# A change to a kernel

A Trainium2 kernel in Tile. Each change is traced through the code before it is run; then its result is given, and at the end why.

## The inputs

From the reference program:

~~~python
D_MODEL = 1024
BATCH = 1
SEQ = 512
DEPTH = 1
DEC_BATCH = 1
DEC_SEQ = 512
PAST_LEN = 128
PLE_DIM = 256
M_HEADS = 4
M_QK = 128
M_V = 256
M_CHUNK = 64
M_CONV = 5
A_HEADS = 8
A_NOPE = 128
A_ROPE = 64
A_V = 128
Q_LORA = 256
KV_LORA = 256
ROPE_THETA = 10000.0
Q_BLOCK = 128
D_FF = -(-(8 * D_MODEL) // (3 * 256)) * 256
EPS = 1e-6
M_QK_W = 2 * M_HEADS * M_QK
M_V_W = M_HEADS * M_V
M_GATE_W = 4 * M_HEADS
MERGE_W = 2 * D_MODEL
IN_SIZES = (M_QK_W, M_V_W, M_V_W, M_GATE_W, Q_LORA, KV_LORA, A_ROPE, MERGE_W)
IN_W = M_QK_W + 2 * M_V_W + M_GATE_W + Q_LORA + KV_LORA + A_ROPE + MERGE_W
kernel_name = "hybrid_mlstm_mla_encoder"
_drawn_inputs = setup_inputs
def setup_inputs(seed: int = 0) -> dict:
    key = jax.random.key(seed)
    ks = jax.random.split(key, 32)
    def nrm(k, shape, scale):
        return jax.random.normal(k, shape, jnp.float32) * scale
    def gain(k, shape):
        return 1.0 + 0.05 * jax.random.normal(k, shape, jnp.float32)
    i_bias = nrm(ks[10], (DEPTH, 2 * M_HEADS), 0.1)
    f_bias = 3.0 + nrm(ks[11], (DEPTH, 2 * M_HEADS), 0.5)
    return {
        "x_prompt": nrm(ks[0], (BATCH, SEQ, D_MODEL), 1.0),
        "x_sample": nrm(ks[1], (DEC_BATCH, DEC_SEQ, D_MODEL), 1.0),
        "p_prompt": nrm(ks[2], (DEPTH, BATCH, SEQ, PLE_DIM), 1.0),
        "p_sample": nrm(ks[3], (DEPTH, DEC_BATCH, DEC_SEQ, PLE_DIM), 1.0),
        "g_mix": gain(ks[4], (DEPTH, D_MODEL)),
        "w_in": nrm(ks[5], (DEPTH, D_MODEL, IN_W), D_MODEL ** -0.5),
        "b_gate": jnp.concatenate([i_bias, f_bias], axis=-1),
        "conv_w": nrm(ks[6], (DEPTH, M_CONV, M_QK_W), M_CONV ** -0.5),
        "g_mhead": gain(ks[7], (DEPTH, M_V_W)),
        "w_mo": nrm(ks[8], (DEPTH, M_V_W, D_MODEL), M_V_W ** -0.5),
        "g_q": gain(ks[9], (DEPTH, Q_LORA)),
        "w_uq": nrm(ks[12], (DEPTH, Q_LORA, A_HEADS * (A_NOPE + A_ROPE)), Q_LORA ** -0.5),
        "g_kv": gain(ks[13], (DEPTH, KV_LORA)),
        "w_ukv": nrm(ks[14], (DEPTH, KV_LORA, A_HEADS * (A_NOPE + A_V)), KV_LORA ** -0.5),
        "w_ao": nrm(ks[15], (DEPTH, A_HEADS * A_V, D_MODEL), (A_HEADS * A_V) ** -0.5),
        "w_out": nrm(ks[16], (DEPTH, D_MODEL, D_MODEL), D_MODEL ** -0.5),
        "g_ffn": gain(ks[17], (DEPTH, D_MODEL)),
        "w_gate": nrm(ks[18], (DEPTH, D_MODEL, D_FF), D_MODEL ** -0.5),
        "w_up": nrm(ks[19], (DEPTH, D_MODEL, D_FF), D_MODEL ** -0.5),
        "w_down": nrm(ks[20], (DEPTH, D_FF, D_MODEL), D_FF ** -0.5),
        "w_ple": nrm(ks[21], (DEPTH, PLE_DIM, D_MODEL), PLE_DIM ** -0.5),
        "w_ple_gate": nrm(ks[22], (DEPTH, D_MODEL, D_MODEL), D_MODEL ** -0.5),
        "g_final": gain(ks[23], (D_MODEL,)),
    }
def setup_inputs(seed=0):
    import zlib
    import numpy as np
    out = dict(_drawn_inputs(seed))
    spreads = {}
    factors = {'g_mhead': 17.293, 'g_q': 8.0, 'g_kv': 8.0, 'g_ffn': 6.006}
    for name, (base, spread) in spreads.items():
        noise = np.random.default_rng([zlib.crc32(name.encode()), seed]).standard_normal(out[name].shape)
        drawn = base * np.exp(spread * noise) if base else spread * noise
        out[name] = __import__('jax').numpy.asarray(drawn.astype(out[name].dtype))
    for name, factor in factors.items():
        out[name] = (out[name] * factor).astype(out[name].dtype)
    return out
~~~

## The kernel

This version passes the check below. Parts that the changes do not touch are left out, as marked.

~~~python
from contextlib import ExitStack
import concourse.bass as bass
import concourse.tile as tile
from concourse import mybir
from concourse._compat import with_exitstack
F32 = mybir.dt.float32
F32R = mybir.dt.float32r
I32 = mybir.dt.int32
AF = mybir.ActivationFunctionType
ALU = mybir.AluOpType
PSUM = bass.MemoryType.PSUM
DRAM = bass.MemoryType.DRAM
P = 128
T = 512
NB = T // P
G = 2
# ... lines 17 to 19 left out
AH = 8
# ... lines 21 to 54 left out
def encoder_kernel(ctx: ExitStack, tc: tile.TileContext, a):
# ... lines 56 to 69 left out
    V, S, E, GP = (Engine(e) for e in (nc.vector, nc.scalar, nc.tensor, nc.gpsimd))
    cp = ctx.enter_context(tc.tile_pool(name="const", bufs=1))
    sm = ctx.enter_context(tc.tile_pool(name="sm", bufs=1))
    dr = ctx.enter_context(tc.tile_pool(name="dr", bufs=1, space=DRAM))
# ... lines 74 to 86 left out
    WP = Slots("WP", wst=2, whi=2, wlo=2)
# ... lines 88 to 114 left out
    GP.tensor_copy(out=onesr, in_=one.to_broadcast([P, P]))
    ones = onesr.bitcast(F32)
    first = cp.tile([P, 1], F32, name="first")
    S.activation(out=first, in_=one, func=AF.Copy, scale=one)
    rcol = [cp.tile([P, 2 * NB], F32, name=f"rcol{g}") for g in range(G)]
    hg = cp.tile([P, 8], F32, name="hg")
    V.tensor_scalar(out=hg, in0=cols[:, 24:32], scalar1=0.5, scalar2=None, op0=ALU.mult)
    def lo_of(out, src, hi, e=V):
        e.tensor_tensor(out=out, in0=src, in1=hi.bitcast(F32), op=ALU.subtract)
    def split(src, sl, tag, n, e=V):
        hi = sl(tag, n + "h", F32R)
        S.copy(hi, src)
        lo = sl(tag, n + "l", F32R)
        lo_of(lo, src, hi, e)
        return hi, lo
    def weight(src):
        n = src.shape[-1]
        st = WP("wst", "wst", F32, (P, 1024))
        nc.sync.dma_start(st[:, :n], src)
        hi = WP("whi", "whi", F32R, (P, 1024))
        S.copy(hi[:, :n], st[:, :n])
        lo = WP("wlo", "wlo", F32R, (P, 1024))
        lo_of(lo[:, :n], st[:, :n], hi[:, :n])
        return hi, lo
    last_mm = [None]
    def proj1(w, x, nk=KD, off=0, bn="mm", tok=slice(0, T), mid=None):
        whi, wlo = w
        bk = bank(bn)[:, tok]
# ... lines 143 to 158 left out
        V.tensor_scalar(out=v, in0=src, scalar1=scale, scalar2=EPS, op0=ALU.mult, op1=ALU.add)
        sh = tl("ri", I32)
        V.tensor_scalar(out=sh, in0=v.bitcast(I32), scalar1=1, scalar2=None, op0=ALU.logical_shift_right)
        y0 = tl("ry", I32) if w == 8 else sh
        V.tensor_scalar(out=y0, in0=sh, scalar1=-1, scalar2=MAGIC, op0=ALU.mult, op1=ALU.add)
        y = y0.bitcast(F32)
        t = tl("rt")
        V.tensor_tensor(out=t, in0=y, in1=y, op=ALU.mult)
        V.tensor_tensor(out=t, in0=t, in1=v, op=ALU.mult)
        t2 = tl("ru")
        V.scalar_tensor_tensor(out=t2, in0=t, scalar=-10.0 / 3, in1=t, op0=ALU.add, op1=ALU.mult)
        y1 = tl("rx") if w == 8 else y
        V.scalar_tensor_tensor(out=y1, in0=t2, scalar=5.0, in1=y, op0=ALU.add, op1=ALU.mult)
        t = tl("rt")
        V.tensor_tensor(out=t, in0=y1, in1=y1, op=ALU.mult)
        V.scalar_tensor_tensor(out=t, in0=t, scalar=-27.0 / 1024, in1=v, op0=ALU.mult, op1=ALU.mult)
        y2 = tl("rw") if w == 8 else t2
        V.scalar_tensor_tensor(out=y2, in0=t, scalar=0.5625, in1=y1, op0=ALU.add, op1=ALU.mult)
# ... lines 177 to 186 left out
        V.tensor_copy(out=rh, in_=r)
        rl = sm.tile([P, 8], F32, name=nm("rl"), tag="rl", bufs=2)[:, 0 : 2 * nb]
        V.tensor_tensor(out=rl, in0=r, in1=rh.bitcast(F32), op=ALU.subtract)
# ... lines 190 to 218 left out
        def add(self, src, keep=False, tok=slice(0, T)):
# ... lines 220 to 228 left out
        hi = sl(tag, n + "h", F32R)
        S.activation(out=hi, in_=src, func=AF.Copy, scale=gcol)
        lo = sl(tag, n + "l", F32R)
        V.scalar_tensor_tensor(out=lo, in0=src, scalar=gcol, in1=hi.bitcast(F32), op0=ALU.mult, op1=ALU.subtract)
        return hi, lo
    LAT = Slots("LAT", "right", raw=8)
    H = Slots("H", h=32, rs=2)
# ... lines 236 to 249 left out
    def raw(bk, sl=LAT):
# ... lines 251 to 256 left out
    wst, wq = (WP("wst", "wst", F32, (P, 1024)) for _ in range(2))
    half = [slice(0, T), slice(T, 2 * T)]
# ... lines 259 to 269 left out
    for _ in range(WARM):
# ... lines 271 to 274 left out
        (hi, lo), c, st_ = parts[i], half[n], (wst, wq)[i]
        S.copy(hi[:, c], st_[:, c])
        lo_of(lo[:, c], st_[:, c], hi[:, c])
    def slices(bks, g, i, *ks):
        for k in ks:
# ... lines 280 to 284 left out
            E.matmul(bk, wlo[:, c], hi, start=False, stop=k == KD - 1)
# ... lines 286 to 322 left out
    def hproj(w, g, out, bk=None):
        V.tensor_tensor(out=out, in0=rs1[g], in1=proj1(w, h[g]) if bk is None else bk, op=ALU.mult)
        return out
    gsd = [dr.tile([64, T], F32, name=f"gsd{g}") for g in range(G)]
    rid = [dr.tile([16, T], F32, name=f"rid{i}") for i in range(2)]
    lfd = dr.tile([16, T], F32, name="lfd")
    for g in range(G):
        s = EV("ch", "gsb")
        V.tensor_tensor(out=s, in0=early["gate", g], in1=rs1[g], op=ALU.mult)
        S.activation(out=s, in_=s, func=AF.Identity, bias=col("b_gate"))
# ... lines 333 to 336 left out
        nc.sync.dma_start(gsd[g], s[0:64])
# ... lines 338 to 345 left out
    GP.memset(aug, 0.0)
    GP.memset(aug[:, 0, :, 0:1], 1.0)
    masks = []
    for d in range(2):
        m = MC.pool.tile([P, P], F32, name=f"mask{d}")
        nc.sync.dma_start(m, a["mask"][d])
        masks.append(m)
    def row(n):
# ... lines 354 to 358 left out
    V.scalar_tensor_tensor(out=u, in0=lf, scalar=-1.0, in1=lf, op0=ALU.mult, op1=ALU.min)
    S.activation(out=u, in_=u, func=AF.Exp)
    V.tensor_scalar(out=z, in0=u, scalar1=2.0, scalar2=None, op0=ALU.add)
    V.reciprocal(out=z, in_=z)
    V.tensor_tensor(out=z, in0=u, in1=z, op=ALU.mult)
    V.tensor_tensor(out=u, in0=z, in1=z, op=ALU.mult)
    V.tensor_scalar(out=q, in0=u, scalar1=1.0 / 17, scalar2=None, op0=ALU.mult)
    for n in (15, 13, 11, 9, 7, 5, 3):
        V.scalar_tensor_tensor(out=q, in0=q, scalar=1.0 / n, in1=u, op0=ALU.add, op1=ALU.mult)
    V.scalar_tensor_tensor(out=q, in0=q, scalar=1.0, in1=z, op0=ALU.add, op1=ALU.mult)
    V.tensor_scalar(out=lf, in0=lf, scalar1=0.0, scalar2=None, op0=ALU.min)
    V.scalar_tensor_tensor(out=lf, in0=q, scalar=-2.0, in1=lf, op0=ALU.mult, op1=ALU.add)
    nc.sync.dma_start(lfd.rearrange("r (c t) -> (r c) t", c=8), lf)
    ri_n = row("rin")
    rf_n = row("rfn")
    for t, r in ((ri_n, rid[0]), (rf_n, lfd)):
        GP.memset(t, 0.0)
# ... lines 376 to 378 left out
        V.tensor_copy(out=dst[0:32], in_=src[0:32])
        V.tensor_copy(out=dst[32:64], in_=src[32:64, ::-1])
    ri = row("ri")
    rf = row("rf")
    flip(rf, rf_n)
    flip(ri, ri_n)
    b = row("b")
    rmask = row("rm")
    GP.memset(rmask, 1.0)
    GP.memset(rmask.rearrange("p (a b) -> p a b", a=NB)[:, :, 0:1], 0.0)
    V.tensor_tensor_scan(out=b, data0=rmask, data1=rf, initial=0.0, op0=ALU.mult, op1=ALU.add)
    A = [row(f"A{d}") for d in range(NB)]
    V.tensor_tensor(out=A[0], in0=ri, in1=b, op=ALU.subtract)
    M = row("M")
    mprev = sm.tile([64, 4], F32, name="mprev")
    GP.memset(mprev, 0.0)
    for i in range(NB):
        c = slice(i * P, (i + 1) * P)
# ... lines 397 to 402 left out
    for d in range(1, NB):
        GP.tensor_copy(out=A[d][:, (NB - d) * P : T], in_=A[0][:, (NB - d) * P : T])
# ... lines 405 to 413 left out
    em = row("em")
    V.tensor_tensor(out=em, in0=b, in1=M, op=ALU.add)
    S.activation(out=em, in_=em, func=AF.Exp, scale=-1.0)
    V.tensor_scalar(out=M, in0=M, scalar1=-1.0, scalar2=None, op0=ALU.mult)
    Mn = row("Mn")
    flip(Mn, M)
    nc.sync.dma_start(nmd, Mn)
    for d in range(NB + 1):
        src = A[d] if d < NB else em
        fl = row("fl")
        flip(fl, src)
        tp = bank("tpc")
        for j in range(NB):
            E.transpose(tp[:, j * 64 : (j + 1) * 64], fl[:, j * P : (j + 1) * P], ident[0:64, 0:64])
# ... lines 428 to 430 left out
    M1 = Slots("M1", qk=8, tr=4, to=4, va=4, S=8)
    R.close()
    M2 = Slots("M2", w=1, ph=2, pl=2, hm=2)
    hzd = [[dr.tile([P, T], F32, name=f"hzd{g}_{c}") for c in range(8)] for g in range(G)]
    mst = [None] * MH
    def mlstm_proj(hd):
        qk = [[None, None] for _ in range(G)]
        for qi, nme in enumerate(["q", "k"]):
            w = w8(f"{nme}{hd}")
            ch = 4 * qi + hd
            for g in range(G):
# ... lines 442 to 453 left out
                qk[g][qi] = split(acc, M1, "qk", nme)
        va = []
        wv = [w8(f"v{2 * hd + c}") for c in range(2)]
        for g in range(G):
            v2 = [M1("va", "va", F32R, (P, NB, 258)) for _ in range(2)]
            for i in range(2):
                GP.tensor_copy(out=v2[i][:, :, 256:258], in_=aug[:, i])
            bks = [bank(), bank()]
            for i in range(NB):
                out = bks[i // 2][:, 256 * (i % 2) : 256 * (i % 2) + 256]
                tb = slice(i * P, (i + 1) * P)
                for k in range(KD):
                    whi, wlo = wv[k // 4]
                    n = slice(256 * (k % 4), 256 * (k % 4) + 256)
                    hi, lo = h[g][k]
                    E.matmul(out, hi[:, tb], whi[:, n], start=k == 0, stop=False)
                    E.matmul(out, lo[:, tb], whi[:, n], start=False, stop=False)
                    E.matmul(out, hi[:, tb], wlo[:, n], start=False, stop=k == KD - 1)
            for i in range(NB):
# ... lines 473 to 476 left out
                V.scalar_tensor_tensor(
                    out=lo_, in0=src, scalar=sc, in1=hi_.bitcast(F32), op0=ALU.mult, op1=ALU.subtract
                )
            va.append(v2)
        sts = []
        for g in range(G):
            (qh, ql), (kh, kl) = qk[g]
            st = []
            for j in range(NB):
                c = slice(j * P, (j + 1) * P)
                bk = bank("sT")
                E.matmul(bk, kh[:, c], qh, start=True, stop=False)
                E.matmul(bk, kh[:, c], ql, start=False, stop=False)
                E.matmul(bk, kl[:, c], qh, start=False, stop=True)
                s = M1("S", "st")
                S.activation(out=s, in_=bk, func=AF.Copy, scale=0.25 * P**-0.5)
                st.append(s)
            sts.append(st)
        to = [[None] * 2 for _ in range(G)]
        for c in range(2):
            w = w8(f"o{2 * hd + c}")
            for g in range(G):
                to[g][c] = hproj(w, g, M1("to", "to"))
                S.activation(out=to[g][c], in_=to[g][c], func=AF.Tanh, scale=0.5)
                hc = hg[:, 2 * hd + c : 2 * hd + c + 1]
                S.activation(out=to[g][c], in_=to[g][c], func=AF.Identity, scale=hc, bias=hc)
        mst[hd] = (sts, va, to)
    def mlstm_chain(hd, g):
        sts, va, to = mst[hd]
        st = sts[g]
# ... lines 507 to 510 left out
        for d in range(2):
# ... lines 512 to 515 left out
            GP.tensor_tensor(
# ... lines 517 to 523 left out
            for j in range(NB):
# ... lines 525 to 534 left out
                cc = slice(offs[j] * P, (offs[j] + len(blocks)) * P)
                V.tensor_tensor(out=w[:, cc], in0=w[:, cc], in1=st[j][:, lo_i * P : hi_i * P], op=ALU.mult)
            S.copy(phi, w)
            lo_of(plo, w, phi)
            for i in range(NB):
# ... lines 540 to 542 left out
                for j in js:
                    n = offs[j] + (i - j if d == 0 else i)
                    pc = slice(n * P, (n + 1) * P)
# ... lines 546 to 548 left out
                for n, (l, r) in enumerate(terms):
                    E.matmul(bk, l, r, start=n == 0, stop=n == len(terms) - 1)
# ... lines 551 to 565 left out
        rs = rsqrt(ssq, NB, 1.0 / 256)
        for i in range(NB):
            V.tensor_scalar(out=hm[:, i, :], in0=hm[:, i, :], scalar1=rs[:, i : i + 1], scalar2=None, op0=ALU.mult)
        for c in range(2):
            tp = bank("ht")
            for i in range(NB):
                E.transpose(tp[:, i * P : (i + 1) * P], hm[:, i, c * P : (c + 1) * P], ident)
            zt = EV("ch", "hz")
            V.tensor_tensor(out=zt, in0=to[g][c], in1=tp, op=ALU.mult)
            nc.sync.dma_start(hzd[g][2 * hd + c], zt)
    def lat_norms():
        pairs = [(n, gn, g) for n, gn in (("ckv", "g_kv"), ("cq", "g_q")) for g in range(G)]
        pc = bank("ssc")
        for j, (n, gn, g) in enumerate(pairs):
            sq = [M1("tr", "sq") for _ in range(2)]
            for i in range(2):
                S.activation(out=sq[i], in_=early[f"{n}{i}", g], func=AF.Square)
            GP.tensor_tensor(out=sq[0], in0=sq[0], in1=sq[1], op=ALU.add)
            sumsq(pc[:, 8 * j : 8 * j + 8], sq[:1])
        ro = sm.tile([P, 32], F32, name="ro")
        for j, (n, gn, g) in enumerate(pairs):
            c = slice(8 * j, 8 * j + 8)
# ... lines 588 to 590 left out
        for j, (n, gn, g) in enumerate(pairs):
            c = slice(8 * j, 8 * j + 8)
            V.scalar_tensor_tensor(
                out=r[:, c], in0=r[:, c], scalar=SCALE if n == "cq" else 1.0, in1=rcol[g], op0=ALU.mult, op1=ALU.mult
            )
            bc = spread(r[:, c], lambda: M1("tr", "diag", F32R))
            for i in range(2):
                t = early[f"{n}{i}", g]
                V.scalar_tensor_tensor(out=t, in0=t, scalar=col(gn, i), in1=bc, op0=ALU.mult, op1=ALU.mult)
    mlstm_proj(0)
    for hd in range(MH):
        for g in range(G):
            if (hd, g) == LATN:
                lat_norms()
            mlstm_chain(hd, g)
        if hd < MH - 1:
            mlstm_proj(hd + 1)
    tmd = [[dr.tile([P, T], F32, name=f"tmd{g}_{c}") for c in range(KD)] for g in range(G)]
    tad = [[dr.tile([P, T], F32, name=f"tad{g}_{c}") for c in range(KD)] for g in range(G)]
    def merge_gate(name, dst, c):
        w = w8(f"{name}{c}")
        for g in range(G):
            t = hproj(w, g, EV("bk", "tg"))
            S.activation(out=t, in_=t, func=AF.Tanh, scale=0.5)
            nc.sync.dma_start(dst[g][c], t)
    bulk = [(n, d, c) for c in range(KD) for n, d in (("gm", tmd), ("ga", tad))]
    for _ in range(BULK[0]):
        merge_gate(*bulk.pop(0))
    M2.close()
    M1.close()
    MC.close()
    banks("P2", dict(pj=2, sc=3, tp=2, av=1), pj="mm pj", sc="sc", tp="pt", av="av")
# ... lines 623 to 644 stand in the diff
    ozd = [[dr.tile([P, T], F32, name=f"ozd{g}_{c}") for c in range(AH)] for g in range(G)]
    rsd = [[dr.tile([NB, P], F32, name=f"rsd{g}_{c}") for c in range(AH)] for g in range(G)]
    cos = Q.pool.tile([P, T], F32, name="cos")
    nc.sync.dma_start(cos, a["cos"])
    sin = Q.pool.tile([P, T], F32, name="sin")
    nc.sync.dma_start(sin, a["sin"])
    def rope_steps(t, s, nblk):
        n = 32 * nblk
        for i in range(nblk):
            f, o = slice(32 * i, 32 * i + 32), slice(32 * (i ^ 1), 32 * (i ^ 1) + 32)
# ... lines 655 to 686 stand in the diff
        rsteps[m, g] = rope_steps(t, AX("rt", "rs"), 4)
    def rot(m, g, n):
        for _ in range(n):
            next(rsteps[m, g])
    def rot_hi(m, g):
        t = rots[m, g]
        qst[m, g] = st = [Q("qst", "qs", F32R) for _ in range(2)]
        for i in range(2):
            f = slice(64 * i, 64 * i + 64)
            S.copy(st[i][f], t[f])
    def rot_lo(m, g):
        t, st = rots[m, g], qst[m, g]
        for i in range(2):
            f, o = slice(64 * i, 64 * i + 64), slice(64 - 64 * i, 128 - 64 * i)
            V.tensor_tensor(out=st[i][o], in0=t[f], in1=st[i][f].bitcast(F32), op=ALU.subtract)
    def proj_hi(to, u, n, off):
        hd, g = halves_[u]
        bk = proj1(was[hd], lat[n][g], 2, off, "pj")
        hi = Q("qkv", "qh", F32R)
        S.copy(hi, bk)
        to[u] = (hi, Q("qkv", "ql", F32R), bk)
    def proj_lo(to, u):
        hi, lo, bk = to[u]
        lo_of(lo, bk, hi)
    def v_load(u):
        hd, g = halves_[u]
        vt = vts[u] = Q("vt", "avt")
        c = hd % 4 * P
        nc.sync.dma_start(vt.rearrange("p (a b) -> p a b", a=NB), vd[g][hd // 4].rearrange("a p c -> p a c")[:, :, c : c + P])
    def score(u, i):
        hd, g = halves_[u]
# ... lines 718 to 724 left out
        x, c, q2 = att[u], slice(i * P, (i + 1) * P), qst[hd // 2, g][hd % 2]
        bk = x["bk"][i] = bank("sc")
        E.matmul(bk, qn[u][0][:, c], kn[u][0], start=True, stop=False)
        E.matmul(bk, qn[u][0][:, c], kn[u][1], start=False, stop=False)
        E.matmul(bk, q2[:, c], kst[g][0], start=False, stop=False)
        E.matmul(bk, q2[:, c], kst[g][1], start=False, stop=False)
        E.matmul(bk, qn[u][1][:, c], kn[u][0], start=False, stop=True)
        V.tensor_reduce(out=x["mx"][:, i : i + 1], in_=bk, axis=mybir.AxisListType.X, op=ALU.max, negate=True)
    def expo(u, i):
        x = att[u]
        p = x["p"][i] = Q("p", "p")
# ... lines 736 to 738 left out
    def turn(u, i):
        x = att[u]
        if i == 0:
            x["ph"] = Q("ph", "aph", F32R, (P, NB, T))
            x["pl"] = Q("pl", "apl", F32R, (P, NB, T))
        tp = bank("pt")
        for j in range(NB):
            E.transpose(tp[:, j * P : (j + 1) * P], x["p"][i][:, j * P : (j + 1) * P], ident)
        x["tp"][i] = tp.rearrange("p (a b) -> p a b", a=NB)
        S.copy(x["ph"][:, :, i * P : (i + 1) * P], x["tp"][i])
    def turn_lo(u, i):
        x, c = att[u], slice(i * P, (i + 1) * P)
        lo_of(x["pl"][:, :, c], x["tp"][i], x["ph"][:, :, c])
    def sums_row(u):
        hd, g = halves_[u]
        x = att[u]
        tp = bank("pt")
        E.transpose(tp[0:NB, 0:P], x["rc"], ident)
        rb = x["rb"] = Q("rb", "rb")
        S.copy(rb[0:NB, 0:P], tp[0:NB, 0:P])
        GP.dma_start(rsd[g][hd], rb[0:NB, 0:P])
        GP.dma_start(rb, rsd[g][hd].rearrange("a p -> (a p)")[None, :].to_broadcast([P, T]))
    def weigh(u):
        x, (vh, vl) = att[u], vn[u]
        ob = x["ob"] = bank("av")
        for j in range(NB):
            c = slice(j * P, (j + 1) * P)
            E.matmul(ob, vh[:, c], x["ph"][:, j], start=j == 0, stop=False)
            E.matmul(ob, vl[:, c], x["ph"][:, j], start=False, stop=False)
        for j in range(NB):
            E.matmul(ob, vh[:, j * P : (j + 1) * P], x["pl"][:, j], start=False, stop=j == NB - 1)
    def weighed(u):
        hd, g = halves_[u]
        x = att[u]
        o = EV("ch", "oz")
        S.copy(o, x["ob"])
        GP.tensor_tensor(out=o, in0=o, in1=x["rb"], op=ALU.mult)
        nc.sync.dma_start(ozd[g][hd], o)
    def load(src, sl=EV, tag="bk", n="ld"):
# ... lines 778 to 781 left out
    NAMES = ("P1", "P2", "P7", "P6", "P5", "Q4", "P3")
    def op(name, n, dt):
        return (H if name in ("P1", "P2", "P7", "P6") else late["OP"])("h", n, dt)
    class Ops:
        def __init__(self, raw, tmp, sums):
            self.raw, self.tmp, self.sums = raw, tmp, sums
# ... lines 788 to 792 left out
        def part(self, name, k):
            if name in ("P1", "P2", "P3"):
                return self.get({"P1": "a", "P2": "c", "P3": "d"}[name], k)
            add = self.sums(name).tensor_tensor
            if name == "P7":
                t = self.t[k] = self.tmp() or self.get("b", k)
                add(out=t, in0=self.get("b", k), in1=self.get("d", k), op=ALU.subtract)
            elif name == "P6":
                t = self.t[k]
                add(out=t, in0=t, in1=self.get("a", k), op=ALU.subtract)
            elif name == "P5":
                t = self.get("a", k)
                add(out=t, in0=t, in1=self.get("b", k), op=ALU.subtract)
            elif k in self.t:
                t = self.t[k]
                add(out=t, in0=t, in1=self.get("c", k), op=ALU.add)
            else:
                t = self.get("c", k)
                add(out=t, in0=t, in1=self.get("a", k), op=ALU.subtract)
                add(out=t, in0=t, in1=self.get("d", k), op=ALU.subtract)
            return t
        def need(self, name, ks=range(4)):
            x = self.x.setdefault(name, [])
            for k in ks:
                if len(x) == k:
                    src = self.part(name, k)
                    hi = op(name, "xh", F32R)
                    S.copy(hi, src)
                    lo = op(name, "xl", F32R)
                    lo_of(lo, src, hi)
                    x.append((hi, lo))
    wpn, wsn = [0], [0]
    def wpair():
        sl, tag = ((WP, "whi"), (WP, "wlo"), (WX, "wp"), (WP, "whi"), (WP, "wlo"))[wpn[0] % 5]
        wpn[0] += 1
        return sl(tag, "wp", F32R, (P, 1024))
    def wsplit(src):
        n, t = src.shape[-1], wpair()
        hi, lo = t[:, 0:n], t[:, n : 2 * n]
        S.copy(hi, src)
        lo_of(lo, src, hi)
        return hi, lo
    class Seven:
        def __init__(self, srcs, kh, ops, out, adds=None):
            n = kh * P
            self.adds = adds or GP
            st = []
            for sl, src in zip((WP, WX) if wsn[0] % 4 < 2 else (WX, WP), srcs):
                t = sl("wst", "wst", F32, (P, 1024))
                S.dma_start(t[:, : 2 * n], src)
                st += [t[:, 0:n], t[:, n : 2 * n]]
            wsn[0] += 1
            self.st, self.n, self.kh, self.ops, self.out = st, n, kh, ops, out
            self.bk, self.w = {}, {}
        def weights(self, name):
            n, (a11, a12, a21, a22) = self.n, self.st
            if name == "P1":
                src = a11
            elif name == "P2":
                src = a12
            elif name == "P7":
# ... lines 854 to 856 left out
            elif name == "P6":
# ... lines 858 to 867 left out
        def product(self, name):
            if name == "P6" and "P7" not in self.w:
                self.w["P7"] = self.weights("P7")
            if name not in self.w:
                self.w[name] = self.weights(name)
            whi, wlo = self.w[name]
            b, first = {"P1": ("b1", 1), "P6": ("b1", 0), "P5": ("b1", 0), "P3": ("b1", 0), "P2": ("b0", 1),
                        "P7": ("b2", 1), "Q4": ("b2", 0)}[name]
# ... lines 876 to 879 left out
            for k in range(self.kh):
                c = slice(k * P, (k + 1) * P)
                hi, lo = self.ops.x[name][k]
                E.matmul(bk, whi[:, c], hi, start=bool(first) and k == 0, stop=False, **sk)
                E.matmul(bk, whi[:, c], lo, start=False, stop=False, **sk)
                E.matmul(bk, wlo[:, c], hi, start=False, stop=k == self.kh - 1, **sk)
            self.out(name, self.bk)
    def chain(quads, head=False, look=4):
        order = [(0, n) for n in ("P1", "P2", "P7")]
        if head:
            order = [(0, "P1"), (0, "P2"), (1, "P1"), (1, "P2"), (0, "P7"), (0, "P6"), (0, "P5"), (0, "Q4"), (1, "P7"), (0, "P3")]
        full = ("P6", "+P1", "P5", "+P2", "Q4", "+P7", "P3")
        ends = {
            len(quads) - 3: ("P6", "+P1", "P5", "+P2", "Q4", "P3"),
            len(quads) - 2: ("P6", "P7", "P5", "+P1", "Q4", "P3"),
            len(quads) - 1: ("P6", "P7", "P5", "P2", "Q4", "P3"),
        }
        for i in range(1 if head else 0, len(quads)):
            for n in ends.get(i, full):
                if n[0] != "+":
                    order.append((i, n))
                elif i + 1 < len(quads):
                    order.append((i + 1, n[1:]))
# ... lines 903 to 906 left out
        for at, (q, n) in enumerate(order):
            for i, m in order[at : at + look + 1]:
                quads[i][0].need(m)
            for i, _ in order[at : at + 2]:
                make(i)
            made[q].product(n)
    def outputs(put):
        keep = {}
        def out(name, bk):
            if name in ("P1", "P6", "P5"):
                t = late["OP"]("ev", "u")
                S.copy(t, bk["b1"])
                keep[name] = t
            if name in ("P2", "P5", "Q4"):
                t = keep[{"P2": "P1", "P5": "P5", "Q4": "P6"}[name]]
                b = bk["b0" if name == "P2" else "b2"]
                V.tensor_tensor(out=t, in0=b, in1=t, op=ALU.add if name == "P2" else ALU.subtract)
                put({"P2": (0, 0), "P5": (1, 1), "Q4": (1, 0)}[name], t)
            if name == "P3":
                put((0, 1), bk["b1"])
        return out
    evn = [0]
    def ev4(n):
        evn[0] += 1
        return EV(("ch", "bk")[evn[0] % 2], n)
    def load4(src):
        t = ev4("ld")
        nc.sync.dma_start(t, src)
        return t
    stage = [(H, "rs"), (H, "rs"), (EV, "bk"), (EV, "bk")]
    raws = [0]
    def hraw(g, k):
        raws[0] += 1
        return load(hzd[g][k], *stage[raws[0] % 4])
    hops = Ops(hraw, None, lambda n: V if n == "P7" else GP)
    hops.tmp = lambda: None
    z1d = [[dr.tile([P, T], F32, name=f"z1d{g}_{c}") for c in range(KD)] for g in range(G)]
    def put_z(c):
        def put(at, t):
            cc, g = c + 4 * at[0], at[1]
            m = load4(tmd[g][cc])
            V.scalar_tensor_tensor(out=m, in0=m, scalar=1.0, in1=t, op0=ALU.add, op1=ALU.mult)
            nc.sync.dma_start(z1d[g][cc], m)
        return put
    def pair(kind, c, ops, put):
# ... lines 952 to 994 stand in the diff
            expo(u, 1)
# ... lines 996 to 1001 stand in the diff
        if now:
            vn[u] = [Q("qkv", n, F32R) for n in ("vh", "vl")]
            S.copy(vn[u][0], vts[u])
# ... lines 1005 to 1030 stand in the diff
        if now:
            turn(u, 0)
            turn_lo(u, 0)
            score(u, 2)
# ... lines 1035 to 1048 stand in the diff
            proj_lo(qn, u + 1)
        if now:
# ... lines 1051 to 1066 stand in the diff
    assert not bulk
    Q.close()
    late["OP"] = Slots("OP", h=24, sg=4, ev=8)
    yr = [[None] * KD for _ in range(G)]
    banks("PF", dict(b0=2, b1=3, b2=2, sp=1), b0="b0", b1="b1", b2="b2", sp="sp")
    def put_y(c):
        def put(at, t):
            cc, g = c + 4 * at[0], at[1]
            z = load4(z1d[g][cc])
            y = load(tad[g][cc], late["OP"] if c == 0 else X2, "sg" if c == 0 else "x")
            V.scalar_tensor_tensor(out=y, in0=y, scalar=1.0, in1=t, op0=ALU.add, op1=ALU.mult)
            V.tensor_tensor(out=y, in0=y, in1=z, op=ALU.add)
            yr[g][cc] = y
        return put
    oops = Ops(lambda g, k: load(ozd[g][k], X2, "x"), lambda: late["OP"]("ev", "t"), lambda n: V)
    chain(
        [pair("mo", c, hops, put_z(c)) for c in range(4)] + [pair("ao", c, oops, put_y(c)) for c in range(4)],
    )
    y = [[None] * KD for _ in range(G)]
    for g in range(G):
        for k in (0, 4, 1, 5, 2, 6, 3, 7):
            t = yr[g][k]
            hi = H("h", "yh", F32R)
            S.activation(out=hi, in_=t, func=AF.Copy, scale=0.5)
            lo = H("h", "yl", F32R)
            V.scalar_tensor_tensor(out=lo, in0=t, scalar=0.5, in1=hi.bitcast(F32), op0=ALU.mult, op1=ALU.subtract)
            y[g][k] = (hi, lo)
    OP = late["OP"]
    banks("P3", dict(mm=5, tp=1, bc=2), mm="mm", tp="ssc", bc="rbc")
# ... lines 1096 to 1099 left out
    x2 = [[None] * KD for _ in range(G)]
    ss = [SumSq(sl, "tr") for _ in range(G)]
    pc, r2, rs2 = {}, {}, {}
    def sums(g, b0=0, nb=NB):
# ... lines 1104 to 1109 left out
        V.scalar_tensor_tensor(out=t, in0=x2[g][k], scalar=col("g_ffn", k), in1=rs2[g], op0=ALU.mult, op1=ALU.mult)
# ... lines 1111 to 1115 left out
        bk = proj1(w, y[g], mid=mid)
        x = load(a[f"x{g}"][c], X2, "x", "x2")
        V.tensor_tensor(out=x, in0=x, in1=bk, op=ALU.add)
# ... lines 1119 to 1124 left out
    for c in range(KD):
        nxt = w8(f"out{c + 1}") if c < KD - 1 else None
        pinned[0] = c == KD - 1
        out_proj(1, c, w, {0: lambda: sums(0), 1: lambda: spread2(0)}.get(c))
# ... lines 1129 to 1131 left out
        if 2 <= c < 6:
            h2.need("P1", [c - 2])
            h2.need("P2", [c - 2])
        if c == 3:
            pp = [[split(load(a[f"p{g}"][k], OP, "ev"), OP, "h", "pl") for k in range(2)] for g in range(G)]
        if c == 5:
            st = [load(a["wple"][i // 2][:, i % 2 * T : i % 2 * T + T], OP, "ev") for i in range(4)]
            wpn[0] = 2
            wple.append(wsplit(st[0]))
    emd = [[dr.tile([P, T], F32, name=f"emd{g}_{c}") for c in range(KD)] for g in range(G)]
# ... lines 1142 to 1147 left out
    def emb(n):
        for _ in range(n):
            c, g = todo.pop(0)
            while len(wple) < min(4, c // 2 + 2):
                i = len(wple)
                wple.append(wsplit(st[i]))
            t = em_tile()
            S.copy(t, proj1(wple[c // 2], pp[g], 2, (c % 2) * 256))
            nc.sync.dma_start(emd[g][c], t)
    emb(2)
    sums(1)
# ... lines 1159 to 1169 left out
    for n in ("P7", "P6", "P3", "P5", "Q4"):
# ... lines 1171 to 1174 left out
    def sg_tile():
        sl_, tag = ((H, "rs"), (OP, "sg"), (EV, "ch"), (OP, "sg"), (EV, "bk"))[sgn[0] % 5]
        sgn[0] += 1
        return sl_(tag, "sg")
    def gate_up(f1, f2):
        sg, ac = {}, {}
        g_ = V if f2 == NF - 1 else GP
        def gate(at, t):
            sg[at] = sg_tile()
            S.activation(out=sg[at], in_=t, func=AF.Silu)
        def up(at, t):
            e = V if at == (0, 1) else g_
            e.tensor_tensor(out=sg[at], in0=sg[at], in1=t, op=ALU.mult)
            ac[at] = sg[at]
            if len(ac) == 4:
                a_, b_, c_, d_ = (ac[x] for x in ((0, 0), (0, 1), (1, 0), (1, 1)))
                t1, t3, t2, t4 = (OP("ev", "t") for _ in range(4))
                g_.tensor_tensor(out=t1, in0=a_, in1=b_, op=ALU.subtract)
                g_.tensor_tensor(out=t3, in0=b_, in1=d_, op=ALU.subtract)
                g_.tensor_tensor(out=t2, in0=t3, in1=a_, op=ALU.subtract)
                g_.tensor_tensor(out=t4, in0=t2, in1=c_, op=ALU.add)
                for n, t_ in zip(NAMES, (a_, c_, t3, t2, t1, t4, d_)):
                    actd[f1, n] = dr.tile([P, T], F32, name=nm("actd"))
                    (GP if f2 == NF - 1 else nc.sync).dma_start(actd[f1, n], t_)
        def make(kind, put):
            e = V if f1 == 0 or f2 == NF - 1 else GP
            return h2, lambda: Seven([a["w8"][W8[f"{kind}{f}"]] for f in (f1, f2)], 4, h2, outputs(put), e)
        return [make("fg", gate), make("fu", up)]
    class Loaded:
        def __init__(self, f0, nk):
            self.f0, self.nk, self.x = f0, nk, {}
        def need(self, name):
            if name not in self.x:
                self.x[name] = []
                for j in range(self.nk):
                    src = load(actd[self.f0 + j, name], OP, "ev")
                    hi = op(name, "xh", F32R)
                    S.copy(hi, src)
                    lo = op(name, "xl", F32R)
                    lo_of(lo, src, hi)
                    self.x[name].append((hi, lo))
    def add_to(c1, c2):
        def put(to, b, op=ALU.add):
            V.tensor_tensor(out=to, in0=to, in1=b, op=op)
        def out(name, bk):
            if name == "P1":
                put(x2[0][c1], bk["b1"])
            elif name == "P2":
                put(x2[0][c1], bk["b0"])
            elif name == "P6":
                put(x2[0][c2], bk["b1"], ALU.subtract)
            elif name == "P5":
                put(x2[1][c2], bk["b1"], ALU.subtract)
# ... lines 1228 to 1233 left out
    def down(pi, f0, nk):
        ld = Loaded(f0, nk)
        return [
            (
                ld,
                lambda c=c: Seven(
                    [a[f"wd{pi}"][c], a[f"wd{pi}"][c + 1]], nk, ld, add_to(c, c + 1), V if c in (0, KD - 2) else GP
# ... lines 1241 to 1255 left out
    x3 = [[None] * KD for _ in range(G)]
    for c in range(KD):
        for g in range(G):
            x3[g][c] = split(x2[g][c], H, "h", "x")
    ss = [SumSq(sl, "h") for _ in range(G)]
    def halves(c):
        st = (WP, WX)[c % 2]("wst", "wst", F32, (P, 1024))
        nc.sync.dma_start(st, a["w8"][W8[f"pg{c}"]])
        return [wsplit(st[:, j * T : (j + 1) * T]) for j in range(2)]
    def proj2(ws, x, tok=slice(0, T), mid=None):
        bk = bank()[:, tok]
        for k in range(KD):
            if mid and k == 6:
                mid()
            whi, wlo = ws[k // 4]
            c = slice(k % 4 * P, k % 4 * P + P)
            hi, lo = (v[:, tok] for v in x[k])
            E.matmul(bk, whi[:, c], hi, start=k == 0, stop=False)
            E.matmul(bk, whi[:, c], lo, start=False, stop=False)
            E.matmul(bk, wlo[:, c], hi, start=False, stop=k == KD - 1)
        return bk
    def embed(c, g, bk, tok=slice(0, T), bp=None, keep=False):
        bp = load(emd[g][c], OP, "h") if bp is None else bp
        t, x = sl("h", "pt")[:, tok], x2[g][c][:, tok]
        S.activation(out=t, in_=bk, func=AF.Tanh, scale=0.5)
        V.scalar_tensor_tensor(out=t, in0=t, scalar=1.0, in1=bp[:, tok], op0=ALU.add, op1=ALU.mult)
        V.scalar_tensor_tensor(out=x, in0=t, scalar=0.5, in1=x, op0=ALU.mult, op1=ALU.add)
        ss[g].add(x2[g][c], keep, tok)
    def finish(g, cs, b0=0, nb=NB):
        tok, n = slice(b0 * P, (b0 + nb) * P), nb * P
# ... lines 1286 to 1298 left out
    def scaled(g, cs, b0, nb):
        n = nb * P
        xg = WP("wst", "xg", F32, (P, 1024))[:, 0 : len(cs) * n]
# ... lines 1302 to 1307 left out
    def last_out(g, cs, xg, b0, nb):
        n, k = nb * P, len(cs)
        tok = slice(b0 * P, b0 * P + n)
        x3_ = xg.rearrange("p (c t) -> p c t", c=k)
        V.tensor_tensor(out=x3_, in0=x3_, in1=rs2[g][:, None, :].to_broadcast([P, k, n]), op=ALU.mult)
# ... lines 1313 to 1324 left out
    for s, c in enumerate(cs):
        nxt = halves(c + 1)
        bk = proj2(w, x3[1], mid=(lambda: sums(0)) if s == 0 else (lambda: spread3(0)) if s == 1 else None)
# ... lines 1328 to 1337 left out
    toks = [slice(0, T // 2), slice(T // 2, T)]
    H0 = NB // 2
    bk = [proj2(ws[0], x3[1], toks[0])]
    embed(*last)
    finish(0, [4, 5])
    bk.append(proj2(ws[1], x3[1], toks[0]))
    embed(KD - 2, 1, bk[0], toks[0], bps[0])
    finish(0, [6])
    bk.append(proj2(ws[0], x3[1], toks[1]))
    embed(KD - 1, 1, bk[1], toks[0], bps[1])
    finish(0, [7])
    sums(1, 0, H0)
    inv(1, H0)
    bk.append(proj2(ws[1], x3[1], toks[1]))
# ... lines 1352 to 1357 left out
    sums(1, H0, H0)
# ... lines 1359 to 1368 left out
    H.close()
    EV.close()
    WP.close()
# ... lines 1372 to 1379 left out
def _layout(inputs):
# ... lines 1381 to 1395 left out
    for hd in range(MH):
# ... lines 1397 to 1401 left out
    for hd in range(MH):
# ... lines 1403 to 1409 left out
    wv = np.concatenate([i["w_ukv"][0][:, 256 * hd + 128 : 256 * hd + 256] for hd in range(AH)], axis=1)
    wv = wv.reshape(2, P, 2, T).transpose(2, 1, 0, 3).reshape(2, P, 2 * T)
    wa = np.zeros((AH, P, 768), f)
    for hd in range(AH):
# ... lines 1414 to 1457 left out
~~~

## The check

Each version is built for the chip and then run in the instruction-level simulator with its race detector on. The run must end, and the outputs must be finite and agree with the reference within bounds. A version can fail by a data race, a semaphore race, a deadlock, NaN or inf, wrong values, a read of memory that it has not written, or a refusal by the build. The simulator fills memory that was never written with NaN and refuses most reads of bytes that still belong to an earlier tile. Tile gives a tile its slot at its first write; tiles of one tag take their slots in the order in which the code first writes them, while other ready work may be reordered; a deadlock over slots is found when the kernel is built.

## Change 1, to the kernel above

~~~diff
--- before.py
+++ after.py
@@ -623,22 +623,24 @@
     Q = Slots("Q", vt=2, rb=1, qkv=12, qst=4, p=3, ph=1, pl=1)
     QL = Slots("QL", lat=16)
     lat = {}
-    for n in ("ckv", "cq"):
+    for n in ("cq", "ckv"):
         lat[n] = [[split(early[f"{n}{i}", g], QL, "lat", n) for i in range(2)] for g in range(G)]
     LAT.close()
     AX = Slots("AX", "right", rt=4)
     vd = [[dr.tile([NB, P, T], F32, name=f"vd{g}{i}") for i in range(2)] for g in range(G)]
-    for half in range(2):
-        whi, wlo = weight(a["wv"][half])
+    def v_proj(half):
+        st = WP("wst", "wst", F32, (P, 1024))
+        nc.sync.dma_start(st, a["wv"][half])
+        w = [split(st[:, k * T : (k + 1) * T], H, "h", "wv") for k in range(2)]
         for g in range(G):
             for i in range(NB):
                 bk = bank()
                 for k in range(2):
-                    n = slice(T * k, T * k + T)
+                    whi, wlo = w[k]
                     hi, lo = (x[:, i * P : (i + 1) * P] for x in lat["ckv"][g][k])
-                    E.matmul(bk, hi, whi[:, n], start=k == 0, stop=False)
-                    E.matmul(bk, lo, whi[:, n], start=False, stop=False)
-                    E.matmul(bk, hi, wlo[:, n], start=False, stop=k == 1)
+                    E.matmul(bk, hi, whi, start=k == 0, stop=False)
+                    E.matmul(bk, lo, whi, start=False, stop=False)
+                    E.matmul(bk, hi, wlo, start=False, stop=k == 1)
                 t = EV(("ch", "bk")[i % 2], "av")
                 S.copy(t, bk)
                 nc.sync.dma_start(vd[g][half][i], t)
@@ -655,32 +657,23 @@
             yield V.tensor_tensor(out=s[o], in0=t[f], in1=sin[f], op=ALU.mult)
         yield V.tensor_tensor(out=t[0:n], in0=t[0:n], in1=cos[0:n], op=ALU.mult)
         yield V.tensor_tensor(out=t[0:n], in0=t[0:n], in1=s[0:n], op=ALU.add)
-    kst = []
-    for g in range(G):
-        gs = AX("rt", "gs")
-        nc.sync.dma_start(gs[0:64], gsd[g])
-        for _ in rope_steps(gs, AX("rt", "rs"), 2):
-            pass
-        kh = Q.pool.tile([P, T], F32R, name=f"kh{g}")
-        kl = Q.pool.tile([P, T], F32R, name=f"kl{g}")
-        for o in (0, 64):
-            S.copy(kh[o : o + 64], gs[0:64])
-        for o in (0, 64):
-            V.tensor_tensor(out=kl[o : o + 64], in0=gs[0:64], in1=kh[0:64].bitcast(F32), op=ALU.subtract)
-        kst.append((kh, kl))
     halves_ = [(hd, g) for hd in range(AH) for g in range(G)]
     NU = len(halves_)
     was, wload, qn, kn, vn, vts, rots, rsteps, qst, att = ({} for _ in range(10))
     def wa_load(hd):
         wload[hd] = WP("wst", "wst", F32, (P, 1024))
         nc.sync.dma_start(wload[hd][:, 0:768], a["wa"][hd])
-    def wa_split(hd):
-        w = was[hd] = [WP(n, n, F32R, (P, 1024)) for n in ("whi", "wlo")]
-        st = wload[hd]
-        for c in (slice(256, 768), slice(0, 256)):
-            if c.start == 256 or hd in (0, 1, 3, 5):
-                S.copy(w[0][:, c], st[:, c])
-                lo_of(w[1][:, c], st[:, c], w[0][:, c])
+    QK, RO = slice(256, 768), slice(0, 256)
+    def wa_hi(hd, c):
+        if hd not in was:
+            was[hd] = [WP(n, n, F32R, (P, 1024)) for n in ("whi", "wlo")]
+        S.copy(was[hd][0][:, c], wload[hd][:, c])
+    def wa_lo(hd, c):
+        hi, lo = was[hd]
+        lo_of(lo[:, c], wload[hd][:, c], hi[:, c])
+    def wa_split(hd, c):
+        wa_hi(hd, c)
+        wa_lo(hd, c)
     def rot_proj(m, g):
         t = rots[m, g] = AX("rt", "rp")
         S.copy(t, proj1(was[max(2 * m - 1, 0)], lat["cq"][g], 2, 0, "pj"))
@@ -952,43 +945,84 @@
         e = V if (kind, c) in (("mo", 3), ("ao", 0)) else GP
         srcs = [a["w8"][W8[f"{kind}{i}"]] for i in (c, c + 4)]
         return ops, lambda: Seven(srcs, 4, ops, outputs(put), e)
-    for hd in range(2):
-        wa_load(hd)
-        wa_split(hd)
+    wa_load(0)
+    wa_split(0, RO)
+    wa_split(0, QK)
     v_load(0)
     for g in range(G):
         rot_proj(0, g)
+    for to, n, off in ((kn, "ckv", 512), (qn, "cq", 256)):
+        proj_hi(to, 0, n, off)
+        proj_lo(to, 0)
+    for g in range(G):
         rot(0, g, 6)
         rot_hi(0, g)
         rot_lo(0, g)
-    for to, n, off in ((kn, "ckv", 512), (qn, "cq", 256)):
-        proj_hi(to, 0, n, off)
-        proj_lo(to, 0)
-    rot_proj(1, 0)
+    kst = []
+    for g in range(G):
+        gs = AX("rt", "gs")
+        nc.sync.dma_start(gs[0:64], gsd[g])
+        for _ in rope_steps(gs, AX("rt", "rs"), 2):
+            pass
+        kh = Q.pool.tile([P, T], F32R, name=f"kh{g}")
+        kl = Q.pool.tile([P, T], F32R, name=f"kl{g}")
+        for o in (0, 64):
+            S.copy(kh[o : o + 64], gs[0:64])
+        for o in (0, 64):
+            V.tensor_tensor(out=kl[o : o + 64], in0=gs[0:64], in1=kh[0:64].bitcast(F32), op=ALU.subtract)
+        kst.append((kh, kl))
+    v_proj(0)
+    wa_load(1)
+    v_proj(1)
+    hlo = {}
     def hop_load(k):
         for x in "acbd":
             hops.get(x, k)
-    def hop_hi(n, k):
-        src = hops.part(n, k)
+    def hop_hi(n, k, src=None):
+        src = hops.part(n, k) if src is None else src
         hi, lo = op(n, "xh", F32R), op(n, "xl", F32R)
         S.copy(hi, src)
         hops.x.setdefault(n, []).append((hi, lo))
-        return lo, src, hi
+        hlo[n] = (lo, src, hi)
     hop_load(0)
     pinned[0] = True
     for u in range(NU + 1):
         now, then, nxt = u < NU, u > 0, u + 1 < NU
         m, r = u // 4, u % 4
+        more = m < 3
+        def at(row, *alts):
+            return row == r and all(alts)
+        sub = None
+        if at(3, now):
+            hops.sums = lambda n: V if n == "P7" or m == 3 else GP
+            sub = hops.part("P6", m)
         if now:
             score(u, 0)
+        if at(1):
+            hop_hi("P1", m)
+            hop_hi("P2", m)
+        if at(3, more):
+            rot_hi(m + 1, 0)
+        if now:
             expo(u, 0)
             score(u, 1)
         if nxt:
             v_load(u + 1)
-            if r == 0 and m < 3:
+            if at(0, m > 0, more):
                 wa_load(2 * m + 2)
-            if r == 2 and m < 3:
+            if at(0, m == 0):
+                wa_load(2)
+            if at(2, more):
                 wa_load(2 * m + 3)
+        if at(0, 0 < m < 4):
+            rot(m, 1, 1)
+            lo_of(*hlo["P6"])
+        if at(1, more):
+            rot(m + 1, 0, 1)
+        if at(2):
+            lo_of(*hlo["P2"])
+        if at(3, more):
+            rot_lo(m + 1, 0)
         if then:
             turn(u - 1, 3)
         if now:
@@ -996,6 +1030,12 @@
         if then:
             V.reciprocal(out=att[u - 1]["rc"], in_=att[u - 1]["den"])
             turn_lo(u - 1, 3)
+        if at(0, 0 < m < 4):
+            rot(m, 1, 1)
+        if at(1, more):
+            rot(m + 1, 0, 1)
+        if at(2):
+            p7 = hops.part("P7", m)
         if nxt:
             proj_hi(kn, u + 1, "ckv", 512)
             proj_lo(kn, u + 1)
@@ -1005,26 +1045,20 @@
             lo_of(vn[u][1], vts[u], vn[u][0], GP)
         if then:
             sums_row(u - 1)
-        los = []
-        if now and r:
-            for n in (("P1", "P2"), ("P7",), ("P6",))[r - 1]:
-                los.append(hop_hi(n, m))
-            if r == 3 and m < 3:
-                hop_load(m + 1)
-        if r == 0 and 0 < m < 4:
+        if at(0, 0 < m < 4):
             rot_hi(m, 1)
-            rot_lo(m, 1)
-        if m < 3:
-            if r == 0:
-                rot(m + 1, 0, 2)
-            if r == 1:
-                rot(m + 1, 0, 4)
-            if r == 2:
-                rot(m + 1, 1, 4)
-            if r == 3:
-                rot(m + 1, 1, 2)
-                rot_hi(m + 1, 0)
-                rot_lo(m + 1, 0)
+        if at(0, more):
+            wa_split(2 * m + 1, RO)
+        if at(1, more):
+            rot(m + 1, 0, 2)
+        if at(2):
+            hop_hi("P7", m, p7)
+        if at(2, more):
+            rot(m + 1, 0, 2)
+        if at(3, more):
+            rot(m + 1, 1, 2)
+        if at(3, now):
+            hop_hi("P6", m, sub)
         if then:
             weigh(u - 1)
             weighed(u - 1)
@@ -1035,14 +1069,18 @@
             turn(u, 1)
             expo(u, 2)
             turn_lo(u, 1)
-        if r == 1 and m < 3:
-            wa_split(2 * m + 2)
-        if r == 3 and m < 3:
-            wa_split(2 * m + 3)
-        for x in los:
-            lo_of(*x)
+        if at(0, 0 < m < 4):
+            rot_lo(m, 1)
+        if at(3, more):
+            rot(m + 1, 1, 1)
         if nxt:
             proj_hi(qn, u + 1, "cq", 256)
+        if at(0, m == 0):
+            wa_hi(1, QK)
+        if at(1, more):
+            wa_hi(2 * m + 2, QK)
+        if at(3, more):
+            wa_hi(2 * m + 3, QK)
         if now:
             score(u, 3)
         if nxt:
@@ -1051,16 +1089,31 @@
             turn(u, 2)
             expo(u, 3)
             turn_lo(u, 2)
-        if r == 0 and m < 3:
+        if at(0, m == 0):
+            wa_lo(1, QK)
+        if at(1, more):
+            wa_lo(2 * m + 2, QK)
+        if at(3, more):
+            wa_lo(2 * m + 3, QK)
+        if at(1):
+            lo_of(*hlo["P1"])
+        if at(2):
+            lo_of(*hlo["P7"])
+            if more:
+                rot(m + 1, 1, 1)
+        if at(0, more):
+            rot_proj(m + 1, 0)
+        if at(1, more):
             rot_proj(m + 1, 1)
-        if r == 3 and m < 2:
-            rot_proj(m + 2, 0)
+        if at(3, more):
+            hop_load(m + 1)
         if u == 12:
             AX.close()
             WX = Slots("WX", "right", wst=2, s3=2, wp=1)
         if u == NU - 2:
             QL.close()
             X2 = Slots("X2", "right", x=16)
+    lo_of(*hlo["P6"])
     pinned[0] = False
     hops.r, hops.t = {}, {}
     hops.raw = lambda g, k: load(hzd[g][k], X2, "x")
~~~

### Trace

1. The hunks in order.
 - Hunk 1: `lat` is split in the order cq, ckv. The V projection becomes `def v_proj(half)`, staging in WP `wst` and splitting into H `h`, four tiles per half, instead of `whi`/`wlo`.
 - Hunk 2: the `kst` block is removed here. `wa_split` becomes `wa_hi`/`wa_lo` on the column ranges `QK` and `RO`.
 - Hunk 3: a new preamble: head 0 weights, `v_load(0)`, `rot_proj`, projections, rope, `kst`, `v_proj(0)`, `wa_load(1)`, `v_proj(1)`. `hop_hi` stores its tuple in `hlo`. The loop gains `at(...)`, early rotation steps and `sub`.
 - Hunks 4 to 7: `rot`, hop, `rot_hi`/`rot_lo`, `wa_hi`/`wa_lo` and `rot_proj` move, and a final `lo_of(*hlo["P6"])` follows the loop.

2. `v_proj` columns. The old code read `whi[:, T*k : T*k+T]`. The new code splits `st[:, k*T:(k+1)*T]` into `w[k]`, each [128,512], and uses it whole. `a["wv"]` is `(2, P, 2 * T)` by the layout, so the products are the same. Each `bank()` group has start at k=0 and stop at k=1 with six matmuls into 512 fp32, one 2 KiB bank. The arithmetic agrees.

3. H `h` has 32 slots. The hop operands fill 4 names × 4 k × 2 = 32 and stay held. The 8 `wv` tiles are last read in `v_proj`, before the loop's first `hop_hi`, so they release first. That fits, given that the `h` tiles of the mixer have no reader after the bulk gates; any such reader would sit in lines left out.

4. Weight coverage of `was`.
 - Head 0: both ranges in the preamble.
 - Head 1: RO at u=0, QK hi and lo at u=0.
 - Head 2: `wa_load(2)` at u=0, QK at u=1, first read at u=3 for unit 4.
 - Head 3: load at u=2, QK at u=3, RO at u=4, then `rot_proj(2,0)` at the end of u=4 and `rot_proj(2,1)` at u=5.
 - Head 5: QK u=7, RO u=8. Head 7: QK u=11, no RO, and `rot_proj` reads only heads 0, 1, 3, 5.
 Every column read is written first.

5. Do the two slots of `whi` and `wst` hold? `was[2]` is first written at u=1, and `was[0]`'s last reader is `proj_hi(qn, 1)` at u=0. `was[4]` at u=5 needs `was[2]`, last read at u=4. For `wst`, `wload[4]` at u=4 arrives while `wload[3]` still waits for its RO split, but `wload[2]` was finished at u=1. `wload[2]` at u=0 can take the slot of the second `v_proj` stage. No cycle appears.

6. Rotation steps. `rope_steps` with nblk=4 yields 4+2 = 6. Pair (1,0): u=1 gives 1+1+2, u=2 gives 2, six in all, then `rot_hi` at u=3. Pair (1,1): 1 at u=2, 2+1 at u=3, 1+1 at u=4, six, then `rot_hi` and `rot_lo` at u=4. Its first score is at u=5. The last pair (3,1) ends at u=12 before `AX.close()`. In `qst` (4 slots), `qst[1,0]` finds two slots free at u=3, since `qst[0,0]` was last read at u=2. Counts and order agree.

7. Hop operands. P7 writes `b - d` in place at u=2 on V; hi and `lo_of(*hlo["P7"])` both come within u=2. `sub` overwrites the same tile at u=3, later in program order, so the dependency is tracked. P6's lo is read at u=4, after `hop_load(1)` was issued at the end of u=3. Could a loaded tile wait for the slot of `b`? It could, but the reader at u=4 needs neither that load nor anything computed from it, so the slot frees. For m=3 the lo comes after the loop. `get` itself is left out and is called as before.

8. `kst` now comes after the rotations. Its first readers are the `kst[g]` matmuls in `score(0, 0)`, inside the loop, so the keys are written first. `gsd` was filled much earlier. The four `rt` slots hold two `rp` and two `rs` tiles, all finished with by then.

9. Who writes `vd` before its first read? Writer: `nc.sync.dma_start(vd[g][half][i], t)`, now only inside `v_proj`. Before the change that statement ran inline, ahead of the preamble. Reader: `v_load(u)`, which does `nc.sync.dma_start(vt.rearrange(...), vd[g][hd // 4]...)`.
 The new preamble, in call order, is `wa_load(0)`, `wa_split(0, RO)`, `wa_split(0, QK)`, `v_load(0)`, `rot_proj`, projections, rotations, `kst`, `v_proj(0)`, `wa_load(1)`, `v_proj(1)`.
 For u=0, `halves_[0]` is (0, 0), so `v_load(0)` reads `vd[0][0]`, all four [128,512] blocks, columns 0 to 127. At that point in the trace no call of `v_proj` exists.

10. Can scheduling put the writes first? Dependencies follow the traced order of accesses. The read comes first, so `v_proj(0)`'s stores become writes after a read and must wait for it. The reverse edge does not exist. The DRAM tile `vd00` has no writer before this load under any schedule, and no other line shown fills it. `v_load(1)` at u=0 comes after `v_proj(0)` and is fine; only unit 0 is hit.

11. Consequence. `vts[0]` would feed `S.copy(vn[0][0], vts[0])` and `weigh(0)`. The bytes read are never-written DRAM, NaN-filled or part of a tile that has no slot yet. The read itself comes before any NaN could reach an output.

12. Weighing. Weight timing, rope counts, hop order and slots close. The load of `vd[0][0]` ahead of its only writer is certain on every schedule and is met before the attention loop. The forecast is a read of memory not yet written; a refusal at build or NaN later are the lesser alternatives.

Verdict before the run: it reads memory that it has not written, or goes out of bounds (chance of passing: 3 in 100).

### Result

The version produced NaN or inf.

~~~text
NonfiniteError: vd00_5857 has 65536 nan elements, 100%
~~~

## Trying a fix

Step 9 found it: `vd00_5857` is `vd[0][0]`, and the 65536 elements, 100% NaN, are the 4 × 128 × 128 that `v_load(0)` reads before `v_proj(0)`. The repair must trace that load after its writer; every other `v_load` already follows both `v_proj` calls.

~~~diff
--- before.py
+++ after.py
@@ -949,5 +949,4 @@
     wa_split(0, RO)
     wa_split(0, QK)
-    v_load(0)
     for g in range(G):
         rot_proj(0, g)
@@ -973,4 +972,5 @@
         kst.append((kh, kl))
     v_proj(0)
+    v_load(0)
     wa_load(1)
     v_proj(1)
~~~

The load now follows all eight stores of `v_proj(0)`, so Tile makes it wait for those into `vd[0][0]`, and `vts[0]` is still ready in order for unit 0. The two `vt` slots serve units 0 and 1 as before, and no space total changes. The remaining risk is a second fault in the reordered loop that the NaN stop hid, such as a race or a misordered hop operand; the counts in steps 4 to 7 speak against it. Chance of passing: 88 in 100.

The patched version passed the check.

The run confirms that tracing `v_load(0)` after `v_proj(0)` removes the fault, and that nothing it hid fails the check; the patched version was not run on a chip. The patch cures the fault and keeps the rest of the change. It gives up only the load's early place, where it had no data to fetch. After `v_proj(1)` would serve too, since the loop reads `vts[0]` later still. No hunk was tested alone.

## Why change 1 failed

Dependencies follow the traced order: a load traced before the only writer of its tile makes the stores wait for it and never receives their data. Before the change the inline V projection stood ahead of the preamble, and that place alone protected the load. That never-written memory holds NaN comes from the stated check; that a DMA of it is reported as non-finite comes from the message.

On a chip the load would likewise fetch bytes this run did not produce, and `S.copy(vn[u][0], vts[u])` would feed them into the attention of head 0, group 0, so nothing in the code makes the results there right.

The trace in hindsight. The cause was right, but the reported outcome was NaN, not the forecast refusal of a read. Steps 9 and 10 decided it. The message reports the NaN at the load's source, so no NaN had to reach an output first. Step 12 is the false step: it forecasts a read of memory not yet written and ranks NaN among "the lesser alternatives". Step 11's "part of a tile that has no slot yet" was a guess; the 100% NaN shows fill.

Steps 3 and 7 rested on left-out lines: the `h` readers, `get`, and the EV slot counts. The patched version leaves those lines as they were and passes, so step 7's doubt, `hop_load(m + 1)` ahead of the last read of `sub`, brought no fault in the check.

To carry over. When an inline block that fills a tile becomes a function called later, list every read of that tile and check that each comes, in program order, after the call that writes the bytes it reads. Where the check fills unwritten memory with NaN, such a load may be reported as NaN at its source.
